# A change to a kernel

A Trainium2 kernel in raw Bass. Each change is traced through the code before it is run; then its result is given, and at the end why.

## The inputs

From the reference program:

~~~python
D_MODEL = 1024
BATCH = 1
SEQ = 512
DEPTH = 1
MLA_HEADS = 4
MLA_Q_RANK = 384
MLA_KV_RANK = 256
MLA_NOPE = 128
MLA_ROPE = 64
MLA_V = 128
ROPE_THETA = 10000.0
ATTN_BLOCK = 128
GLA_HEADS = 4
GLA_DK = 64
GLA_DV = 128
GLA_GATE_RANK = 16
GLA_GATE_NORM = 16.0
GLA_CHUNK = 64
MIX_WIDTH = MLA_HEADS * MLA_V + GLA_HEADS * GLA_DV
IN_SIZES = (MLA_Q_RANK, MLA_KV_RANK, MLA_ROPE,
            GLA_HEADS * GLA_DK, GLA_HEADS * GLA_DK, GLA_HEADS * GLA_DV,
            GLA_GATE_RANK, GLA_GATE_RANK, GLA_HEADS * GLA_DV)
IN_WIDTH = sum(IN_SIZES)
PEER_HEADS = 8
PEER_NKEYS = 128
PEER_EXPERTS = PEER_NKEYS * PEER_NKEYS
PEER_DKEY = 256
PEER_TOPK = 16
PEER_BLOCK = 128
NORM_EPS = 1e-6
kernel_name = 'hymba_mla_gla_peer_adaln_encoder'
_drawn_inputs = setup_inputs
def setup_inputs(seed: int = 0) -> dict:
    key = jax.random.key(seed)
    ks = jax.random.split(key, 32)
    L, D = DEPTH, D_MODEL
    nrm = lambda k, shape, fan: jax.random.normal(k, shape, jnp.float32) * (fan ** -0.5)
    gain = lambda k, shape: 1.0 + 0.05 * jax.random.normal(k, shape, jnp.float32)
    x = jax.random.normal(ks[0], (BATCH, SEQ, D), jnp.float32)
    c = jax.random.normal(ks[1], (BATCH, D), jnp.float32)
    offsets = jax.random.randint(ks[2], (BATCH, 1), 0, 1024, dtype=jnp.int32)
    positions = jnp.arange(SEQ, dtype=jnp.int32)[None, :] + offsets
    return {
        'x': x,
        'c': c,
        'positions': positions,
        'w_ada': 0.5 * nrm(ks[3], (L, D, 6 * D), D),
        'b_ada': 0.01 * jax.random.normal(ks[4], (L, 6 * D), jnp.float32),
        'g_pre_mix': gain(ks[5], (L, D)),
        'g_post_mix': gain(ks[6], (L, D)),
        'w_in': nrm(ks[7], (L, D, IN_WIDTH), D),
        'g_q_latent': gain(ks[8], (L, MLA_Q_RANK)),
        'w_q_up': nrm(ks[9], (L, MLA_Q_RANK, MLA_HEADS * (MLA_NOPE + MLA_ROPE)), MLA_Q_RANK),
        'g_kv_latent': gain(ks[10], (L, MLA_KV_RANK)),
        'w_kv_up': nrm(ks[11], (L, MLA_KV_RANK, MLA_HEADS * (MLA_NOPE + MLA_V)), MLA_KV_RANK),
        'w_gate_fwd': nrm(ks[12], (L, GLA_GATE_RANK, GLA_HEADS * GLA_DK), GLA_GATE_RANK),
        'b_gate_fwd': 0.1 * jax.random.normal(ks[13], (L, GLA_HEADS * GLA_DK), jnp.float32),
        'w_gate_bwd': nrm(ks[14], (L, GLA_GATE_RANK, GLA_HEADS * GLA_DK), GLA_GATE_RANK),
        'b_gate_bwd': 0.1 * jax.random.normal(ks[15], (L, GLA_HEADS * GLA_DK), jnp.float32),
        'g_gla_norm': gain(ks[16], (L, GLA_DV)),
        'w_out': nrm(ks[17], (L, MIX_WIDTH, D), MIX_WIDTH),
        'g_pre_ffn': gain(ks[18], (L, D)),
        'g_post_ffn': gain(ks[19], (L, D)),
        'w_peer_q': nrm(ks[20], (L, D, PEER_HEADS * PEER_DKEY), D),
        'sub_keys_1': nrm(ks[21], (L, PEER_NKEYS, PEER_DKEY // 2), PEER_DKEY // 2),
        'sub_keys_2': nrm(ks[22], (L, PEER_NKEYS, PEER_DKEY // 2), PEER_DKEY // 2),
        'expert_u': nrm(ks[23], (L, PEER_EXPERTS, D), D),
        'expert_v': nrm(ks[24], (L, PEER_EXPERTS, D), D),
    }
def setup_inputs(seed=0):
    import zlib
    import numpy as np
    out = dict(_drawn_inputs(seed))
    spreads = {}
    factors = {'g_q_latent': 4.312, 'g_post_ffn': 3.942}
    for name, (base, spread) in spreads.items():
        noise = np.random.default_rng([zlib.crc32(name.encode()), seed]).standard_normal(out[name].shape)
        drawn = base * np.exp(spread * noise) if base else spread * noise
        out[name] = __import__('jax').numpy.asarray(drawn.astype(out[name].dtype))
    for name, factor in factors.items():
        out[name] = (out[name] * factor).astype(out[name].dtype)
    return out
~~~

## The kernel

This version passes the check below. Parts that the changes do not touch are left out, as marked.

~~~python
import concourse.bass as bass
from concourse import mybir
from contextlib import ExitStack
P = 128
D, SEQ = 1024, 512
KD, NT = D // P, SEQ // P
Q_RANK, KV_RANK = 384, 256
MLA_H, NOPE, ROPE, DV = 4, 128, 64, 128
GLA_H, DK, CHUNK = 4, 64, 64
NCH = SEQ // CHUNK
GATE_RANK, GATE_NORM = 16, 16.0
PH, NKEYS, DKEY, TOPK = 8, 128, 256, 16
NEXP = NKEYS * NKEYS
EPS = 1e-6
THETA = 10000.0
TWO_PI = 6.283185307179586
PI_A = 6.28125
PI_B = 0.001934051513671875
PI_C = TWO_PI - PI_A - PI_B
HALF_PI = 1.5707963267948966
PI_MAX = 3.1415925
ROUND = 12582912.0
NEG = -3.0e38
N_MOD = 6 * KD
COL_B = 0
COL_GPM, COL_GQM, COL_GPF, COL_GQF = N_MOD, N_MOD + 8, N_MOD + 16, N_MOD + 24
COL_GQL = N_MOD + 32
COL_GKVL = COL_GQL + 3
COL_BG = COL_GKVL + 2
COL_GGLA = COL_BG + 4
COL_INV, COL_SIGN, COL_EPS = COL_GGLA + 1, COL_GGLA + 2, COL_GGLA + 3
NCOLS = COL_EPS + 1
SC1, SH1, GT1, SC2, SH2, GT2 = (k * KD for k in range(6))
MOD_ORDER = (1, 0, 2, 4, 3, 5)
K_ID, K_ONES, K_TRI, K_SCAN, K_IOTA = 0, P, 2 * P, 3 * P, 3 * P + SEQ
NCONST = K_IOTA + TOPK
IN_TILES = 16
IN_CHUNKS = IN_TILES + 4
CQ, CKV, KR, KRS, QG, KG, GL, RG = 0, 3, 5, 6, 7, 9, 11, 12
NB = 8
GROUP = NT * TOPK
O_COLS = 0
O_CONST = O_COLS + NCOLS + (NCOLS & 1)
O_KEYS = O_CONST + NCONST
O_X = 1280
O_SMALL = O_X + NT * D
O_UP = 5600
O_W = O_UP + 5120
O_ADA = O_W + 8 * 1024
O_H1T = O_ADA + 8192
O_LAT = O_H1T + KD * SEQ
O_KROPE = O_LAT + 5 * SEQ
O_QG = O_KROPE + SEQ
O_KG = O_QG + 2 * SEQ
O_R = O_KG + 2 * SEQ
O_VG = O_R + 4 * SEQ
O_GL = O_VG + 4 * SEQ
O_E = O_GL + SEQ
O_TAB = O_E + 7 * 1024
O_TMP = O_TAB + 2 * SEQ
O_END = O_TMP + 2 * SEQ
SBUF_WORDS = 53200
O_YACC = O_UP
O_RING = O_YACC + NT * D
O_BC = O_H1T
O_H2 = O_GL
O_H2T = O_H2 + NT * D
O_TOPK = O_H2T + KD * SEQ
O_QT = 50128
O_WQ = SBUF_WORDS - 2048
def build(nc, x_d, c_d, pos_d, ada_d, cols_d, const_d, keys_d, win_d, wqup_d, wkvup_d, wgate_d,
          wout_d, wpq_d, uv_d, out_d):
    f32, u32, i32 = mybir.dt.float32, mybir.dt.uint32, mybir.dt.int32
    ACT, ALU, AX = mybir.ActivationFunctionType, mybir.AluOpType, mybir.AxisListType
    ctx = ExitStack()
    with ctx:
        A = ctx.enter_context(nc.sbuf_tensor("arena", [P, SBUF_WORDS], f32))
        ps = ctx.enter_context(nc.psum_tensor("ps", [P, 8, 512], f32))
        def sem(name):
            return ctx.enter_context(nc.semaphore(name))
        def at(off, *shape):
            n = 1
            for s in shape:
                n *= s
            v = A[:, off:off + n]
            if len(shape) == 2:
                return v.rearrange("p (a b) -> p a b", a=shape[0])
            if len(shape) == 3:
                return v.rearrange("p (a b c) -> p a b c", a=shape[0], b=shape[1])
            return v
# ... lines 91 to 96 left out
        keys = at(O_KEYS, 2, NKEYS)
        X = at(O_X, NT, D)
        small = at(O_SMALL, 224)
        mod = small[:, 0:N_MOD]
        ss, sd, rstd = small[:, 48:52], small[:, 52:56], small[:, 56:60]
# ... lines 102 to 105 left out
        eps = cols[:, COL_EPS:COL_EPS + 1]
# ... lines 107 to 129 left out
        mixT = at(O_UP, 8, SEQ)
# ... lines 131 to 142 left out
        bcast = at(O_BC, 4, D)
        wout = at(O_W, KD, D)
        h2, h2T = at(O_H2, NT, D), at(O_H2T, KD, SEQ)
        junk = at(O_RING + NB * 2 * D, 1, D)
        yn = at(O_ADA, 2, D)
        yacc, ring = at(O_YACC, NT, D), at(O_RING, NB, 2 * D)
        wpq, qT = at(O_WQ, KD, DKEY), at(O_QT, 2, SEQ)
        fout = at(O_RING, NT, D)
        o = [O_TOPK]
        def small_buf(n):
            o[0] += n
            assert o[0] <= O_QT
            return A[:, o[0] - n:o[0]]
# ... lines 156 to 168 left out
        adot = small_buf(NT * TOPK).rearrange("p (a b) -> p a b", a=NT)
        agelu = small_buf(NT * TOPK).rearrange("p (a b) -> p a b", a=NT)
        wexp = small_buf(NT * TOPK).rearrange("p (a b) -> p a b", a=NT)
        nmx, tsum, tinv = small_buf(NT), small_buf(NT), small_buf(NT)
        onehot = at(O_KROPE, 2, TOPK, TOPK)
        dg = at(O_QG, 4, P)
        small_in, x_in, up_in = sem("small_in"), [sem(f"x_in{t}") for t in range(NT)], sem("up_in")
        ada_in, ada_used = [sem(f"ada_in{k}") for k in range(4)], sem("ada_used")
        win_in = [sem(f"win_in{k}") for k in range(8)]
        wout_in, wpq_in = sem("wout_in"), sem("wpq_in")
# ... lines 179 to 203 left out
        y_done, ssy_ready, x1_ready, ssx_ready = (sem("y_done"), sem("ssy_ready"), sem("x1_ready"),
                                                  sem("ssx_ready"))
        h2_ready, h2T_done, h2T_evac = sem("h2_ready"), sem("h2T_done"), sem("h2T_evac")
        query_done, query_evac, scores_done = sem("query_done"), sem("query_evac"), sem("scores_done")
        topk_step, topk_done, topk_exp, gates_ready = (sem("topk_step"), sem("topk_done"),
                                                       sem("topk_exp"), sem("gates_ready"))
        rows_in = [sem(f"rows_in{b}") for b in range(NB)]
        dots_done, gelu_done, weight_done, diag_ready = (sem("dots_done"), sem("gelu_done"),
                                                         sem("weight_done"), sem("diag_ready"))
        slot_summed, y_taken, y_zero = sem("slot_summed"), sem("y_taken"), sem("y_zero")
        rope_ready, tinv_done = sem("rope_ready"), sem("tinv_done")
        ssf_ready, out_ready, out_written = sem("ssf_ready"), sem("out_ready"), sem("out_written")
        def linker(eng, own):
            count = {}
            def tell(ins, s=own):
                count[s.name] = count.get(s.name, 0) + 1
                ins.then_inc(s, 1)
            def link(ins, s=own):
                tell(ins, s)
                eng.wait_ge(s, count[s.name])
            return tell, link
        def hold(eng, s, value):
            eng.wait_ge(s, value)
            if not isinstance(value, int):
                eng.nop(nofuse=True)
# ... lines 229 to 234 left out
        def wait_unit_evacuated(pe, u):
            if 4 <= u < 8:
                pe.wait_ge(up_dve, u - 3)
            else:
                pe.wait_ge(up_act, u + 1 if u < 4 else u - 3)
        block = ctx.enter_context(nc.Block())
        @block.sync
        def _(sp):
            sp.dma_start(cols, cols_d).then_inc(small_in, 16)
            sp.dma_start(const, const_d).then_inc(small_in, 16)
            sp.dma_start(craw, c_d.partition_broadcast(P)).then_inc(small_in, 16)
            sp.dma_start(pos_i.bitcast(i32), pos_d.partition_broadcast(P)).then_inc(small_in, 16)
            for t in range(NT):
                sp.dma_start(X[:, t], x_d[t * P:(t + 1) * P, :]).then_inc(x_in[t], 16)
            def load_win(n):
                if n >= 8:
                    sp.wait_ge(lat_done, n - 7)
                sp.dma_start(wring[:, n % 8], win_d[:, n, :]).then_inc(win_in[n % 8], 16)
            sp.wait_ge(ada_used, 8)
            for n in range(8):
                load_win(n)
            sp.dma_start(keys, keys_d).then_inc(up_in, 16)
            sp.dma_start(wgate[0:32], wgate_d).then_inc(up_in, 16)
            sp.dma_start(wqup, wqup_d).then_inc(up_in, 16)
            sp.dma_start(wkvup, wkvup_d).then_inc(up_in, 16)
            for n in range(8, IN_CHUNKS):
                load_win(n)
            sp.wait_ge(vg_done, NT)
            sp.wait_ge(kdec_ready, 8)
            sp.wait_ge(qdec_ready, 8)
            sp.dma_start(wout, wout_d).then_inc(wout_in, 16)
            sp.wait_ge(mix_ready, GLA_H)
            sp.dma_start(wpq, wpq_d[0]).then_inc(wpq_in, 16)
            with sp.Fori(1, PH) as h:
                sp.wait_ge(query_done, h * 2)
                sp.dma_start(wpq, wpq_d[bass.ds(h, 1)].rearrange("o p k n -> p (o k) n")).then_inc(wpq_in, 16)
            for t in range(NT):
                sp.wait_ge(out_ready, t + 1)
                sp.dma_start(out_d[t * P:(t + 1) * P, :], fout[:, t]).then_inc(out_written, 16)
            sp.wait_ge(out_written, 16 * NT)
        @block.gpsimd
        def _(pool):
            g = nc.gpsimd
            _, link = linker(pool, pool_step)
            for n in range(24):
                if n >= 4:
                    pool.wait_ge(ada_used, 2 * (n - 3))
                g.dma_start(ada[:, n % 4], ada_d[:, n, :, :]).then_inc(ada_in[n % 4], 16)
            pool.wait_ge(vg_done, NT)
            for d in range(2):
                for h in range(GLA_H):
                    r0 = 64 * (1 - h % 2)
                    link(g.memset(qdec[r0:r0 + 64, d, h], 0.0), zeros_ready)
            for i in range(4):
                pool.wait_ge(decay_ready, 2 * i + 1)
                link(g.tensor_tensor(kinv[:, i], kgT[:, i % 2], gtmp[:, 1], ALU.mult), kdec_ready)
                pool.wait_ge(decay_ready, 2 * i + 2)
                link(g.tensor_tensor(kdecT[:, i], kgT[:, i % 2], gtmp[:, 2], ALU.mult), kdec_ready)
            pool.wait_ge(pt_evac, 4 * MLA_H)
            pool.wait_ge(o_done, MLA_H)
            for i in range(4):
                link(g.memset(kdec[64:P, i, 0], 0.0), zeros2)
                link(g.memset(kdec[0:64, i, 1], 0.0), zeros2)
            pool.wait_ge(kdec_ready, 8)
            pool.wait_ge(qdec_ready, 8)
            for d in range(2):
                for h in range(GLA_H):
                    v = att[d][:, h].rearrange("p (t c) -> p t c", t=NT)
                    link(g.memset(v[0:64, :, 64:P], 0.0), zeros2)
                    link(g.memset(v[64:P, :, 0:64], 0.0), zeros2)
            for t in range(NT):
                pool.wait_ge(x1_ready, 2 * t + 2)
                link(g.tensor_tensor(h2[:, t], h2[:, t], bcast[:, 2], ALU.add), h2_ready)
            def fetch(h):
                for t in range(NT):
                    hold(pool, topk_done, 4 * h + t + 1)
                    for s in range(TOPK):
                        n = h * GROUP + t * TOPK + s
                        b = (t * TOPK + s) % NB
                        if not isinstance(h, int) or n >= NB:
                            hold(pool, slot_summed, n - NB + 1)
                        g.indirect_dma_start(
                            ring[:, b], None, uv_d,
                            bass.IndirectOffsetOnAxis(ap=eidx[:, t, s:s + 1], axis=0),
                        ).then_inc(rows_in[b], 16)
            pool.wait_ge(y_done, NT)
            for t in range(NT):
                link(g.memset(yacc[:, t], 0.0), y_zero)
            fetch(0)
            with pool.Fori(1, PH) as h:
                fetch(h)
        @block.scalar
        def _(act):
# ... lines 328 to 425 left out
                act.wait_ge(bc_done, u + 1)
                tell(a.activation(bcast[:, u // 2, (u % 2) * 512:(u % 2 + 1) * 512], ps[:, 4 + u % 4],
                                  ACT.Copy), bc_evac)
            def copy_h2T(t):
                act.wait_ge(h2T_done, t + 1)
                for j in range(2):
                    tell(a.activation(h2T[:, 4 * j:4 * j + 4, t * P:(t + 1) * P],
                                      ps[:, 2 * t + j].rearrange("p (d q) -> p d q", d=4), ACT.Copy), h2T_evac)
            for t in range(NT):
                act.wait_ge(y_done, t + 1)
                link(a.activation(junk[:, 0].rearrange("p (a b) -> p a b", a=2), ps[:, 2 * t:2 * t + 2], ACT.Square,
                                  accum_out=ss[:, t:t + 1]))
                link(a.activation(sd[:, t:t + 1], ss[:, t:t + 1], ACT.Sqrt, scale=1.0 / D, bias=eps),
                     ssy_ready)
                act.wait_ge(x1_ready, 2 * t + 1)
                link(a.activation(junk[:, 0], X[:, t], ACT.Square, accum_out=ssb[:, t:t + 1]))
                link(a.activation(sdb[:, t:t + 1], ssb[:, t:t + 1], ACT.Sqrt, scale=1.0 / D, bias=eps),
                     ssx_ready)
                if t >= 1:
                    copy_h2T(t - 1)
            copy_h2T(NT - 1)
            def copy_query(h, half):
                act.wait_ge(query_done, 2 * h + half + 1)
                if not isinstance(h, int) or h > 0:
                    act.wait_ge(scores_done, 4 * h)
                a.activation(qT[:, half], ps[:, 4 + half], ACT.Copy).then_inc(query_evac, 1)
            def exp_top(h, t):
                act.wait_ge(topk_done, 4 * h + t + 1)
                a.activation(etop[:, t], tops[:, t], ACT.Exp, bias=nmx[:, t:t + 1],
                             accum_out=tsum[:, t:t + 1]).then_inc(topk_exp, 1)
            def pair(h, t, q):
                n = h * GROUP + t * TOPK + 2 * q
                k = slice(2 * q, 2 * q + 2)
                act.wait_ge(dots_done, n + 2)
                a.activation(agelu[:, t, k], adot[:, t, k], ACT.Gelu).then_inc(gelu_done, 1)
                if q == 0:
                    act.wait_ge(gates_ready, 4 * h + t + 1)
                act.wait_ge(gelu_done, h * (GROUP // 2) + t * (TOPK // 2) + q + 1)
                for s in (2 * q, 2 * q + 1):
                    a.activation(wexp[:, t, s:s + 1], agelu[:, t, s:s + 1], ACT.Copy,
                                 scale=gates[:, t, s:s + 1]).then_inc(weight_done, 1)
                for s in (2 * q, 2 * q + 1):
                    m = h * GROUP + t * TOPK + s
                    act.wait_ge(weight_done, m + 1)
                    if not isinstance(h, int) or m >= 4:
                        act.wait_ge(slot_summed, m - 3)
                    a.activation(dg[:, s % 4], ident, ACT.Copy,
                                 scale=wexp[:, t, s:s + 1]).then_inc(diag_ready, 1)
            def weigh(h, more):
                for t in range(NT):
                    for q in range(TOPK // 2):
                        pair(h, t, q)
                        if q == 3:
                            if more and t < 2:
                                copy_query(h + 1, t)
                            if more or t < 3:
                                exp_top(h if t < 3 else h + 1, (t + 1) % NT)
            for half in range(2):
                copy_query(0, half)
            exp_top(0, 0)
            weigh(0, True)
            with act.Fori(1, PH - 1) as h:
                weigh(h, True)
            weigh(PH - 1, False)
            for t in range(NT):
                act.wait_ge(y_taken, NT * (PH - 1) + t + 1)
                link(a.activation(junk[:, 0], yacc[:, t], ACT.Square, accum_out=ss[:, t:t + 1]))
                link(a.activation(sd[:, t:t + 1], ss[:, t:t + 1], ACT.Sqrt, scale=1.0 / D, bias=eps),
                     ssf_ready)
        @block.tensor
        def _(pe):
            mm = nc.tensor.matmul
# ... lines 498 to 522 left out
            for i in range(7, IN_TILES):
                proj_tile(i)
            pe.wait_ge(up_in, 64)
            wait_tile_evacuated(pe, GL)
            pe.wait_ge(ss_read, 2)
            for i in range(4):
                mm(ps[:, 4 + i], wgate[0:32, i // 2, i % 2], glT[0:32], start=True, stop=True).then_inc(z_done, 1)
            pe.wait_ge(z_read, 4)
            for j in range(4):
# ... lines 532 to 654 left out
            for h in range(GLA_H):
                pe.wait_ge(gsq_ready, h + 1)
                mm(ps[:, 4 + h], ones, gsq[:, h % 2], start=True, stop=True).then_inc(gss_done, 1)
            for u in range(8):
                pe.wait_ge(diag_cols, u + 1)
                pe.wait_ge(gsd_ready, u % 4 + 1) if u < 4 else pe.wait_ge(bc_evac, u - 3)
                mm(ps[:, 4 + u % 4], ones, diag8[:, u], start=True, stop=True).then_inc(bc_done, 1)
            pe.wait_ge(wout_in, 16)
            pe.wait_ge(mix_ready, GLA_H)
            pe.wait_ge(bc_evac, 8)
            for t in range(NT):
                for half in range(2):
                    for k in range(KD):
                        last = mm(ps[:, 2 * t + half], mixT[:, k, t * P:(t + 1) * P],
                                  wout[:, k, half * 512:(half + 1) * 512], start=(k == 0), stop=(k == KD - 1))
                last.then_inc(y_done, 1)
            for t in range(NT):
                pe.wait_ge(h2_ready, t + 1)
                for d in range(KD):
                    last = nc.tensor.transpose(ps[:, 2 * t + d // 4, (d % 4) * P:(d % 4 + 1) * P],
                                               h2[:, t, d * P:(d + 1) * P], ident)
                last.then_inc(h2T_done, 1)
            def query(h, half):
                if half == 0:
                    pe.wait_ge(wpq_in, 16 * h + 16)
                if not isinstance(h, int) or h > 0:
                    pe.wait_ge(query_evac, 2 * h - 1 + half)
                for k in range(KD):
                    last = mm(ps[:, 4 + half], wpq[:, k, half * P:(half + 1) * P], h2T[:, k],
                              start=(k == 0), stop=(k == KD - 1))
                last.then_inc(query_done, 1)
            def key_scores(h):
                pe.wait_ge(query_evac, 2 * h + 2)
                if not isinstance(h, int) or h > 0:
                    pe.wait_ge(topk_done, 4 * h)
                for t in range(NT):
                    for half in range(2):
                        c0 = (t % 2) * 256 + half * P
                        last = mm(ps[:, 6 + t // 2, c0:c0 + P], qT[:, half, t * P:(t + 1) * P], keys[:, half],
                                  start=True, stop=True)
                    last.then_inc(scores_done, 1)
            def expert_sums(h, t):
                for s in range(TOPK):
                    n = h * GROUP + t * TOPK + s
                    pe.wait_ge(diag_ready, n + 1)
                    if s == 0 and (not isinstance(h, int) or 4 * h + t >= 2):
                        pe.wait_ge(y_taken, 4 * h + t - 1)
                    for half in range(2):
                        last = mm(ps[:, 2 * (t % 2) + half], dg[:, s % 4],
                                  ring[:, (t * TOPK + s) % NB, D + half * 512:D + (half + 1) * 512],
                                  start=(s == 0), stop=(s == TOPK - 1))
                    last.then_inc(slot_summed, 1)
            def expert_head(h, more):
                if more:
                    query(h + 1, 0)
                expert_sums(h, 0)
                if more:
                    query(h + 1, 1)
                expert_sums(h, 1)
                if more:
                    key_scores(h + 1)
                expert_sums(h, 2)
                expert_sums(h, 3)
            pe.wait_ge(h2T_evac, 2 * NT)
            pe.wait_ge(up_in, 64)
            query(0, 0)
            query(0, 1)
            key_scores(0)
            expert_head(0, True)
            with pe.Fori(1, PH - 1) as h:
                expert_head(h, True)
            expert_head(PH - 1, False)
        @block.vector
        def _(dve):
# ... lines 729 to 873 left out
                link(v.scalar_tensor_tensor(out=mixT[:, 4 + h], in0=grs[:, h % 2], scalar=cols[:, COL_GGLA:COL_GGLA + 1],
                                            in1=rT[:, h], op0=ALU.mult, op1=ALU.mult), mix_ready)
            dve.wait_ge(bc_evac, 8)
            for t in range(NT):
                dve.wait_ge(ssy_ready, t + 1)
                link(v.reciprocal(rstd[:, t:t + 1], sd[:, t:t + 1]))
                link(v.scalar_tensor_tensor(out=yn[:, t % 2].rearrange("p (a b) -> p a b", a=2),
                                            in0=ps[:, 2 * t:2 * t + 2], scalar=rstd[:, t:t + 1],
                                            in1=bcast[:, 0].rearrange("p (a b) -> p a b", a=2),
                                            op0=ALU.mult, op1=ALU.mult))
                link(v.tensor_tensor(X[:, t], X[:, t], yn[:, t % 2], ALU.add), x1_ready)
                dve.wait_ge(ssx_ready, t + 1)
                link(v.reciprocal(rstdb[:, t:t + 1], sdb[:, t:t + 1]))
                link(v.scalar_tensor_tensor(out=h2[:, t], in0=X[:, t], scalar=rstdb[:, t:t + 1], in1=bcast[:, 1],
                                            op0=ALU.mult, op1=ALU.mult), x1_ready)
            STAGES = 13
            def topk_stage(h, t, k):
                step = [2 * k]
                def link(ins, alone=False):
                    step[0] += 1
                    ins.then_inc(topk_step, 1)
                    value = (4 * h + t) * (2 * STAGES - 1) + step[0]
                    if alone:
                        hold(dve, topk_step, value)
                    else:
                        dve.wait_ge(topk_step, value)
                s = [ps[:, 6 + t // 2, (t % 2) * 256 + j * P:(t % 2) * 256 + (j + 1) * P] for j in range(2)]
                lo, hi = slice(0, 8), slice(8, 16)
                cand3 = cand.rearrange("p (a b) -> p a b", a=TOPK)
                oh = onehot.rearrange("p a k j -> p (a k) j")
                if k == 0:
                    hold(dve, scores_done, 4 * h + (t | 1) + 1)
                    link(v.max(v12[:, 0, lo], s[0]), True)
                    link(v.max(v12[:, 1, lo], s[1]), True)
                elif k == 1:
                    link(v.max_index(i12[:, 0, lo], v12[:, 0, lo], s[0]), True)
                    link(v.max_index(i12[:, 1, lo], v12[:, 1, lo], s[1]), True)
                elif k == 2:
                    link(v.match_replace(srest[:, 0], v12[:, 0, lo], s[0], NEG), True)
                    link(v.match_replace(srest[:, 1], v12[:, 1, lo], s[1], NEG), True)
                elif k == 3:
                    link(v.max(v12[:, 0, hi], srest[:, 0]), True)
                    link(v.max(v12[:, 1, hi], srest[:, 1]), True)
                elif k == 4:
                    link(v.max_index(i12[:, 0, hi], v12[:, 0, hi], srest[:, 0]), True)
                    link(v.max_index(i12[:, 1, hi], v12[:, 1, hi], srest[:, 1]))
                elif k == 5:
                    link(v.tensor_tensor(cand3, v12[:, 0].unsqueeze(2).to_broadcast([P, TOPK, TOPK]),
                                         v12[:, 1:2].to_broadcast([P, TOPK, TOPK]), ALU.add), True)
                    link(v.max(tops[:, t, lo], cand), True)
                elif k == 6:
                    link(v.max_index(posn[:, lo], tops[:, t, lo], cand), True)
                    link(v.match_replace(crest, tops[:, t, lo], cand, NEG), True)
                elif k == 7:
                    link(v.max(tops[:, t, hi], crest), True)
                    link(v.max_index(posn[:, hi], tops[:, t, hi], crest))
                elif k == 8:
                    link(v.tensor_single_scalar(pab[:, 0], posn, 4, ALU.logical_shift_right))
                    link(v.tensor_single_scalar(pab[:, 1], posn, 15, ALU.bitwise_and))
                elif k == 9:
                    link(v.tensor_copy(pabf, pab))
                    link(v.tensor_copy(i12f, i12))
                elif k == 10:
                    link(v.tensor_tensor(oh, pabf.rearrange("p a k -> p (a k)").unsqueeze(2).to_broadcast([P, 32, TOPK]),
                                         iota.unsqueeze(1).to_broadcast([P, 32, TOPK]), ALU.is_equal))
                    link(v.tensor_tensor(onehot[:, 0], onehot[:, 0], i12f[:, 0:1].to_broadcast([P, TOPK, TOPK]),
                                         ALU.mult))
                elif k == 11:
                    link(v.tensor_tensor(onehot[:, 1], onehot[:, 1], i12f[:, 1:2].to_broadcast([P, TOPK, TOPK]),
                                         ALU.mult))
                    link(v.tensor_reduce(sel.rearrange("p a k -> p (a k)"), oh, AX.X, ALU.add))
                else:
                    link(v.scalar_tensor_tensor(out=eidx[:, t], in0=sel[:, 0], scalar=float(NKEYS), in1=sel[:, 1],
                                                op0=ALU.mult, op1=ALU.add))
                    v.tensor_scalar(nmx[:, t:t + 1], tops[:, t, 0:1], -1.0, None, ALU.mult).then_inc(topk_done, 1)
            def finish_gates(h, t):
                dve.wait_ge(topk_exp, 4 * h + t + 1)
                v.reciprocal(tinv[:, t:t + 1], tsum[:, t:t + 1]).then_inc(tinv_done, 1)
                dve.wait_ge(tinv_done, 4 * h + t + 1)
                v.tensor_scalar(gates[:, t], etop[:, t], tinv[:, t:t + 1], None, ALU.mult).then_inc(gates_ready, 1)
            def take_sums(h, t):
                dve.wait_ge(slot_summed, h * GROUP + (t + 1) * TOPK)
                if not isinstance(h, int) or h > 0:
                    dve.wait_ge(y_taken, 4 * h + t - 3)
                y = yacc[:, t].rearrange("p (a b) -> p a b", a=2)
                v.tensor_tensor(y, y, ps[:, 2 * (t % 2):2 * (t % 2) + 2], ALU.add).then_inc(y_taken, 1)
            def score_experts(h, more):
                for t in range(NT):
                    ahead = (h, t + 2) if t < 2 else (h + 1, t - 2)
                    following = (h, t + 1) if t < 3 else (h + 1, 0)
                    for s in range(TOPK):
                        b = (t * TOPK + s) % NB
                        dve.wait_ge(rows_in[b], 16 * (h * (GROUP // NB) + (t * TOPK + s) // NB + 1))
                        v.tensor_tensor_reduce(out=ring[:, b, 0:D], in0=ring[:, b, 0:D], in1=h2[:, t], scale=1.0,
                                               scalar=0.0, op0=ALU.mult, op1=ALU.add,
                                               accum_out=adot[:, t, s:s + 1]).then_inc(dots_done, 1)
                        if s >= TOPK - STAGES and (more or t < 2):
                            topk_stage(*ahead, s - (TOPK - STAGES))
                        if s == 4 and t > 0:
                            take_sums(h, t - 1)
                        if s == 4 and t == 0 and not (isinstance(h, int) and h == 0):
                            take_sums(h - 1, NT - 1)
                        if s == 11 and (more or t < 3):
                            finish_gates(*following)
            for k in range(STAGES):
                topk_stage(0, 0, k)
            for k in range(STAGES):
                topk_stage(0, 1, k)
            finish_gates(0, 0)
            dve.wait_ge(y_zero, NT)
            score_experts(0, True)
            with dve.Fori(1, PH - 1) as h:
                score_experts(h, True)
            score_experts(PH - 1, False)
            take_sums(PH - 1, NT - 1)
            for t in range(NT):
                dve.wait_ge(ssf_ready, t + 1)
                link(v.reciprocal(rstd[:, t:t + 1], sd[:, t:t + 1]))
                link(v.scalar_tensor_tensor(out=fout[:, t], in0=yacc[:, t], scalar=rstd[:, t:t + 1], in1=bcast[:, 3],
                                            op0=ALU.mult, op1=ALU.mult))
                link(v.tensor_tensor(fout[:, t], fout[:, t], X[:, t], ALU.add), out_ready)
def kernel(x, c, positions, w_ada, b_ada, g_pre_mix, g_post_mix, w_in, g_q_latent, w_q_up,
           g_kv_latent, w_kv_up, w_gate_fwd, b_gate_fwd, w_gate_bwd, b_gate_bwd, g_gla_norm,
           w_out, g_pre_ffn, g_post_ffn, w_peer_q, sub_keys_1, sub_keys_2, expert_u, expert_v):
    import numpy as np
# ... lines 999 to 1024 left out
    at = np.concatenate([[0], np.cumsum(sizes)])
# ... lines 1026 to 1028 left out
    tiles = np.concatenate([cq, ckv, kr, kr, krs, krs, qg, kg, gf, gb, pad, r], 1)
    tiles = tiles.reshape(KD, P, IN_TILES, P).transpose(1, 2, 0, 3).reshape(P, IN_TILES, KD * P)
# ... lines 1031 to 1045 left out
    wpq = np.asarray(w_peer_q)[0].reshape(KD, P, PH, DKEY).transpose(2, 1, 0, 3)
    keys = np.stack([np.asarray(sub_keys_1)[0].T, np.asarray(sub_keys_2)[0].T], 1)
# ... lines 1048 to 1053 left out
    aps = [nc.dram_tensor(f"in_{k}", a.shape, mb.dt.from_np(a.dtype), kind="ExternalInput").ap()
           for k, a in ins.items()]
    out = nc.dram_tensor("out_y", (SEQ, D), mb.dt.float32, kind="ExternalOutput").ap()
# ... lines 1057 to 1060 left out
~~~

## The check

Each version is built for the chip and then run in the instruction-level simulator with its race detector on. The run must end, and the outputs must be finite and agree with the reference within bounds. A version can fail by a data race, a semaphore race, a deadlock, NaN or inf, wrong values, a read of memory that it has not written, or a refusal by the build. The simulator fills memory that was never written with NaN and refuses most reads of bytes that still belong to an earlier tile.

## Change 1, to the kernel above

~~~diff
--- before.py
+++ after.py
@@ -61,8 +61,11 @@
 O_END = O_TMP + 2 * SEQ
 SBUF_WORDS = 53200
 O_YACC = O_UP
-O_RING = O_YACC + NT * D
+O_DIAG = O_YACC + NT * D
+O_FOUT = O_W
 O_BC = O_H1T
+O_SLOTS = [(O_ADA if b < 4 else O_LAT) + (b % 4) * 2 * D for b in range(NB)]
+O_JUNK = O_LAT + 4 * 2 * D
 O_H2 = O_GL
 O_H2T = O_H2 + NT * D
 O_TOPK = O_H2T + KD * SEQ
@@ -143,11 +146,10 @@
         bcast = at(O_BC, 4, D)
         wout = at(O_W, KD, D)
         h2, h2T = at(O_H2, NT, D), at(O_H2T, KD, SEQ)
-        junk = at(O_RING + NB * 2 * D, 1, D)
-        yn = at(O_ADA, 2, D)
-        yacc, ring = at(O_YACC, NT, D), at(O_RING, NB, 2 * D)
+        junk = at(O_JUNK, 1, D)
+        yacc, ring = at(O_YACC, NT, D), [at(o, 2 * D) for o in O_SLOTS]
         wpq, qT = at(O_WQ, KD, DKEY), at(O_QT, 2, SEQ)
-        fout = at(O_RING, NT, D)
+        fout = at(O_FOUT, NT, D)
         o = [O_TOPK]
         def small_buf(n):
             o[0] += n
@@ -170,8 +172,7 @@
         agelu = small_buf(NT * TOPK).rearrange("p (a b) -> p a b", a=NT)
         wexp = small_buf(NT * TOPK).rearrange("p (a b) -> p a b", a=NT)
         nmx, tsum, tinv = small_buf(NT), small_buf(NT), small_buf(NT)
-        onehot = at(O_KROPE, 2, TOPK, TOPK)
-        dg = at(O_QG, 4, P)
+        dg, onehot = at(O_DIAG, 4, P), at(O_DIAG + 4 * P, 2, TOPK, TOPK)
         small_in, x_in, up_in = sem("small_in"), [sem(f"x_in{t}") for t in range(NT)], sem("up_in")
         ada_in, ada_used = [sem(f"ada_in{k}") for k in range(4)], sem("ada_used")
         win_in = [sem(f"win_in{k}") for k in range(8)]
@@ -211,6 +212,7 @@
         dots_done, gelu_done, weight_done, diag_ready = (sem("dots_done"), sem("gelu_done"),
                                                          sem("weight_done"), sem("diag_ready"))
         slot_summed, y_taken, y_zero = sem("slot_summed"), sem("y_taken"), sem("y_zero")
+        first_query, first_evac = sem("first_query"), sem("first_evac")
         rope_ready, tinv_done = sem("rope_ready"), sem("tinv_done")
         ssf_ready, out_ready, out_written = sem("ssf_ready"), sem("out_ready"), sem("out_written")
         def linker(eng, own):
@@ -302,24 +304,21 @@
                     v = att[d][:, h].rearrange("p (t c) -> p t c", t=NT)
                     link(g.memset(v[0:64, :, 64:P], 0.0), zeros2)
                     link(g.memset(v[64:P, :, 0:64], 0.0), zeros2)
-            for t in range(NT):
-                pool.wait_ge(x1_ready, 2 * t + 2)
-                link(g.tensor_tensor(h2[:, t], h2[:, t], bcast[:, 2], ALU.add), h2_ready)
             def fetch(h):
                 for t in range(NT):
                     hold(pool, topk_done, 4 * h + t + 1)
                     for s in range(TOPK):
                         n = h * GROUP + t * TOPK + s
                         b = (t * TOPK + s) % NB
+                        if isinstance(h, int) and n == NB:
+                            pool.wait_ge(y_done, NT)
+                            link(g.memset(yacc[:, NT - 1], 0.0), y_zero)
                         if not isinstance(h, int) or n >= NB:
                             hold(pool, slot_summed, n - NB + 1)
                         g.indirect_dma_start(
-                            ring[:, b], None, uv_d,
+                            ring[b], None, uv_d,
                             bass.IndirectOffsetOnAxis(ap=eidx[:, t, s:s + 1], axis=0),
                         ).then_inc(rows_in[b], 16)
-            pool.wait_ge(y_done, NT)
-            for t in range(NT):
-                link(g.memset(yacc[:, t], 0.0), y_zero)
             fetch(0)
             with pool.Fori(1, PH) as h:
                 fetch(h)
@@ -426,24 +425,29 @@
                 act.wait_ge(bc_done, u + 1)
                 tell(a.activation(bcast[:, u // 2, (u % 2) * 512:(u % 2 + 1) * 512], ps[:, 4 + u % 4],
                                   ACT.Copy), bc_evac)
-            def copy_h2T(t):
-                act.wait_ge(h2T_done, t + 1)
-                for j in range(2):
-                    tell(a.activation(h2T[:, 4 * j:4 * j + 4, t * P:(t + 1) * P],
-                                      ps[:, 2 * t + j].rearrange("p (d q) -> p d q", d=4), ACT.Copy), h2T_evac)
-            for t in range(NT):
+            def square_y(t):
                 act.wait_ge(y_done, t + 1)
-                link(a.activation(junk[:, 0].rearrange("p (a b) -> p a b", a=2), ps[:, 2 * t:2 * t + 2], ACT.Square,
+                b0 = 2 * (t % 2)
+                link(a.activation(junk[:, 0].rearrange("p (a b) -> p a b", a=2), ps[:, b0:b0 + 2], ACT.Square,
                                   accum_out=ss[:, t:t + 1]))
                 link(a.activation(sd[:, t:t + 1], ss[:, t:t + 1], ACT.Sqrt, scale=1.0 / D, bias=eps),
                      ssy_ready)
-                act.wait_ge(x1_ready, 2 * t + 1)
+            def square_x(t):
+                act.wait_ge(x1_ready, 2 * t + 2)
                 link(a.activation(junk[:, 0], X[:, t], ACT.Square, accum_out=ssb[:, t:t + 1]))
                 link(a.activation(sdb[:, t:t + 1], ssb[:, t:t + 1], ACT.Sqrt, scale=1.0 / D, bias=eps),
                      ssx_ready)
-                if t >= 1:
-                    copy_h2T(t - 1)
-            copy_h2T(NT - 1)
+            def copy_h2T(t):
+                act.wait_ge(h2T_done, t + 1)
+                b0 = 2 if t == 3 else 4
+                for j in range(2):
+                    tell(a.activation(h2T[:, 4 * j:4 * j + 4, t * P:(t + 1) * P],
+                                      ps[:, b0 + j].rearrange("p (d q) -> p d q", d=4), ACT.Copy), h2T_evac)
+            def copy_first_query(t):
+                act.wait_ge(first_query, t + 1)
+                for half in range(2):
+                    tell(a.activation(qT[:, half, t * P:(t + 1) * P], ps[:, 4 + half, t * P:(t + 1) * P], ACT.Copy),
+                         first_evac)
             def copy_query(h, half):
                 act.wait_ge(query_done, 2 * h + half + 1)
                 if not isinstance(h, int) or h > 0:
@@ -474,24 +478,46 @@
             def weigh(h, more):
                 for t in range(NT):
                     for q in range(TOPK // 2):
+                        first = isinstance(h, int) and h == 0 and t == 0
+                        if first and q == 4:
+                            last_tiles()
                         pair(h, t, q)
+                        if q == (5 if first else 3) and more and t < 2:
+                            copy_query(h + 1, t)
                         if q == 3:
-                            if more and t < 2:
-                                copy_query(h + 1, t)
                             if more or t < 3:
                                 exp_top(h if t < 3 else h + 1, (t + 1) % NT)
-            for half in range(2):
-                copy_query(0, half)
+                        if not more and t > 0 and q == 4:
+                            square_sums(t - 1)
+            def last_tiles():
+                square_y(3)
+                square_x(3)
+                copy_h2T(2)
+                copy_h2T(3)
+                for half in range(2):
+                    act.wait_ge(query_done, half + 1)
+                    a.activation(qT[:, half, 2 * P:], ps[:, 4 + half, 2 * P:], ACT.Copy).then_inc(query_evac, 1)
+            def square_sums(t):
+                act.wait_ge(y_taken, NT * (PH - 1) + t + 1)
+                link(a.activation(junk[:, 0], yacc[:, t], ACT.Square, accum_out=ss[:, t:t + 1]))
+                link(a.activation(sd[:, t:t + 1], ss[:, t:t + 1], ACT.Sqrt, scale=1.0 / D, bias=eps),
+                     ssf_ready)
+            square_y(0)
+            square_x(0)
+            square_y(1)
+            copy_h2T(0)
+            square_x(1)
+            copy_first_query(0)
             exp_top(0, 0)
+            square_y(2)
+            copy_h2T(1)
+            square_x(2)
+            copy_first_query(1)
             weigh(0, True)
             with act.Fori(1, PH - 1) as h:
                 weigh(h, True)
             weigh(PH - 1, False)
-            for t in range(NT):
-                act.wait_ge(y_taken, NT * (PH - 1) + t + 1)
-                link(a.activation(junk[:, 0], yacc[:, t], ACT.Square, accum_out=ss[:, t:t + 1]))
-                link(a.activation(sd[:, t:t + 1], ss[:, t:t + 1], ACT.Sqrt, scale=1.0 / D, bias=eps),
-                     ssf_ready)
+            square_sums(3)
         @block.tensor
         def _(pe):
             mm = nc.tensor.matmul
@@ -662,18 +688,48 @@
             pe.wait_ge(wout_in, 16)
             pe.wait_ge(mix_ready, GLA_H)
             pe.wait_ge(bc_evac, 8)
-            for t in range(NT):
+            def project_out(t):
+                b0 = 2 * (t % 2)
+                if t >= 2:
+                    pe.wait_ge(x1_ready, 2 * (t - 2) + 1)
                 for half in range(2):
                     for k in range(KD):
-                        last = mm(ps[:, 2 * t + half], mixT[:, k, t * P:(t + 1) * P],
+                        last = mm(ps[:, b0 + half], mixT[:, k, t * P:(t + 1) * P],
                                   wout[:, k, half * 512:(half + 1) * 512], start=(k == 0), stop=(k == KD - 1))
                 last.then_inc(y_done, 1)
-            for t in range(NT):
+            def transpose_h2(t):
                 pe.wait_ge(h2_ready, t + 1)
+                if t > 0:
+                    pe.wait_ge(first_evac, 2 * min(t, 2))
+                b0 = 2 if t == 3 else 4
                 for d in range(KD):
-                    last = nc.tensor.transpose(ps[:, 2 * t + d // 4, (d % 4) * P:(d % 4 + 1) * P],
+                    last = nc.tensor.transpose(ps[:, b0 + d // 4, (d % 4) * P:(d % 4 + 1) * P],
                                                h2[:, t, d * P:(d + 1) * P], ident)
                 last.then_inc(h2T_done, 1)
+            def first_head(t0, t1):
+                pe.wait_ge(h2T_evac, 2 * t1)
+                for half in range(2):
+                    for k in range(KD):
+                        last = mm(ps[:, 4 + half, t0 * P:t1 * P], wpq[:, k, half * P:(half + 1) * P],
+                                  h2T[:, k, t0 * P:t1 * P], start=(k == 0), stop=(k == KD - 1))
+                    if t0 == 2:
+                        last.then_inc(query_done, 1)
+                if t0 < 2:
+                    last.then_inc(first_query, 1)
+                    pe.wait_ge(first_evac, 2 * t1)
+                    if t0 == 1:
+                        pe.wait_ge(topk_done, 1)
+                    tile_scores(t0)
+                else:
+                    pe.wait_ge(query_evac, 2)
+                    tile_scores(2)
+                    tile_scores(3)
+            def tile_scores(t):
+                for half in range(2):
+                    c0 = (t % 2) * 256 + half * P
+                    last = mm(ps[:, 6 + t // 2, c0:c0 + P], qT[:, half, t * P:(t + 1) * P], keys[:, half],
+                              start=True, stop=True)
+                last.then_inc(scores_done, 1)
             def query(h, half):
                 if half == 0:
                     pe.wait_ge(wpq_in, 16 * h + 16)
@@ -688,20 +744,16 @@
                 if not isinstance(h, int) or h > 0:
                     pe.wait_ge(topk_done, 4 * h)
                 for t in range(NT):
-                    for half in range(2):
-                        c0 = (t % 2) * 256 + half * P
-                        last = mm(ps[:, 6 + t // 2, c0:c0 + P], qT[:, half, t * P:(t + 1) * P], keys[:, half],
-                                  start=True, stop=True)
-                    last.then_inc(scores_done, 1)
-            def expert_sums(h, t):
-                for s in range(TOPK):
+                    tile_scores(t)
+            def expert_sums(h, t, s0=0, s1=TOPK):
+                for s in range(s0, s1):
                     n = h * GROUP + t * TOPK + s
                     pe.wait_ge(diag_ready, n + 1)
                     if s == 0 and (not isinstance(h, int) or 4 * h + t >= 2):
                         pe.wait_ge(y_taken, 4 * h + t - 1)
                     for half in range(2):
                         last = mm(ps[:, 2 * (t % 2) + half], dg[:, s % 4],
-                                  ring[:, (t * TOPK + s) % NB, D + half * 512:D + (half + 1) * 512],
+                                  ring[(t * TOPK + s) % NB][:, D + half * 512:D + (half + 1) * 512],
                                   start=(s == 0), stop=(s == TOPK - 1))
                     last.then_inc(slot_summed, 1)
             def expert_head(h, more):
@@ -715,12 +767,27 @@
                     key_scores(h + 1)
                 expert_sums(h, 2)
                 expert_sums(h, 3)
-            pe.wait_ge(h2T_evac, 2 * NT)
-            pe.wait_ge(up_in, 64)
-            query(0, 0)
-            query(0, 1)
-            key_scores(0)
-            expert_head(0, True)
+            pe.wait_ge(wpq_in, 16)
+            project_out(0)
+            project_out(1)
+            transpose_h2(0)
+            first_head(0, 1)
+            project_out(2)
+            transpose_h2(1)
+            first_head(1, 2)
+            project_out(3)
+            pe.wait_ge(x1_ready, 5)
+            expert_sums(0, 0, 0, TOPK // 2)
+            transpose_h2(2)
+            transpose_h2(3)
+            first_head(2, 4)
+            query(1, 0)
+            expert_sums(0, 0, TOPK // 2, TOPK)
+            query(1, 1)
+            expert_sums(0, 1)
+            key_scores(1)
+            expert_sums(0, 2)
+            expert_sums(0, 3)
             with pe.Fori(1, PH - 1) as h:
                 expert_head(h, True)
             expert_head(PH - 1, False)
@@ -874,18 +941,20 @@
                 link(v.scalar_tensor_tensor(out=mixT[:, 4 + h], in0=grs[:, h % 2], scalar=cols[:, COL_GGLA:COL_GGLA + 1],
                                             in1=rT[:, h], op0=ALU.mult, op1=ALU.mult), mix_ready)
             dve.wait_ge(bc_evac, 8)
-            for t in range(NT):
+            def norms(t):
+                b0 = 2 * (t % 2)
                 dve.wait_ge(ssy_ready, t + 1)
                 link(v.reciprocal(rstd[:, t:t + 1], sd[:, t:t + 1]))
-                link(v.scalar_tensor_tensor(out=yn[:, t % 2].rearrange("p (a b) -> p a b", a=2),
-                                            in0=ps[:, 2 * t:2 * t + 2], scalar=rstd[:, t:t + 1],
+                link(v.scalar_tensor_tensor(out=h2[:, t].rearrange("p (a b) -> p a b", a=2),
+                                            in0=ps[:, b0:b0 + 2], scalar=rstd[:, t:t + 1],
                                             in1=bcast[:, 0].rearrange("p (a b) -> p a b", a=2),
-                                            op0=ALU.mult, op1=ALU.mult))
-                link(v.tensor_tensor(X[:, t], X[:, t], yn[:, t % 2], ALU.add), x1_ready)
+                                            op0=ALU.mult, op1=ALU.mult), x1_ready)
+                link(v.tensor_tensor(X[:, t], X[:, t], h2[:, t], ALU.add), x1_ready)
                 dve.wait_ge(ssx_ready, t + 1)
                 link(v.reciprocal(rstdb[:, t:t + 1], sdb[:, t:t + 1]))
                 link(v.scalar_tensor_tensor(out=h2[:, t], in0=X[:, t], scalar=rstdb[:, t:t + 1], in1=bcast[:, 1],
-                                            op0=ALU.mult, op1=ALU.mult), x1_ready)
+                                            op0=ALU.mult, op1=ALU.mult))
+                link(v.tensor_tensor(h2[:, t], h2[:, t], bcast[:, 2], ALU.add), h2_ready)
             STAGES = 13
             def topk_stage(h, t, k):
                 step = [2 * k]
@@ -902,7 +971,8 @@
                 cand3 = cand.rearrange("p (a b) -> p a b", a=TOPK)
                 oh = onehot.rearrange("p a k j -> p (a k) j")
                 if k == 0:
-                    hold(dve, scores_done, 4 * h + (t | 1) + 1)
+                    alone = isinstance(h, int) and h == 0 and t < 2
+                    hold(dve, scores_done, 4 * h + (t if alone else t | 1) + 1)
                     link(v.max(v12[:, 0, lo], s[0]), True)
                     link(v.max(v12[:, 1, lo], s[1]), True)
                 elif k == 1:
@@ -956,42 +1026,65 @@
                 if not isinstance(h, int) or h > 0:
                     dve.wait_ge(y_taken, 4 * h + t - 3)
                 y = yacc[:, t].rearrange("p (a b) -> p a b", a=2)
-                v.tensor_tensor(y, y, ps[:, 2 * (t % 2):2 * (t % 2) + 2], ALU.add).then_inc(y_taken, 1)
-            def score_experts(h, more):
-                for t in range(NT):
+                sums = ps[:, 2 * (t % 2):2 * (t % 2) + 2]
+                if isinstance(h, int) and h == 0 and t < NT - 1:
+                    v.tensor_copy(y, sums).then_inc(y_taken, 1)
+                else:
+                    v.tensor_tensor(y, y, sums, ALU.add).then_inc(y_taken, 1)
+            def dot(h, t, s):
+                b = (t * TOPK + s) % NB
+                dve.wait_ge(rows_in[b], 16 * (h * (GROUP // NB) + (t * TOPK + s) // NB + 1))
+                v.tensor_tensor_reduce(out=ring[b][:, 0:D], in0=ring[b][:, 0:D], in1=h2[:, t], scale=1.0,
+                                       scalar=0.0, op0=ALU.mult, op1=ALU.add,
+                                       accum_out=adot[:, t, s:s + 1]).then_inc(dots_done, 1)
+            def score_experts(h, more, tiles=range(NT)):
+                for t in tiles:
                     ahead = (h, t + 2) if t < 2 else (h + 1, t - 2)
                     following = (h, t + 1) if t < 3 else (h + 1, 0)
                     for s in range(TOPK):
-                        b = (t * TOPK + s) % NB
-                        dve.wait_ge(rows_in[b], 16 * (h * (GROUP // NB) + (t * TOPK + s) // NB + 1))
-                        v.tensor_tensor_reduce(out=ring[:, b, 0:D], in0=ring[:, b, 0:D], in1=h2[:, t], scale=1.0,
-                                               scalar=0.0, op0=ALU.mult, op1=ALU.add,
-                                               accum_out=adot[:, t, s:s + 1]).then_inc(dots_done, 1)
+                        dot(h, t, s)
                         if s >= TOPK - STAGES and (more or t < 2):
                             topk_stage(*ahead, s - (TOPK - STAGES))
                         if s == 4 and t > 0:
                             take_sums(h, t - 1)
-                        if s == 4 and t == 0 and not (isinstance(h, int) and h == 0):
+                        if s == 4 and t == 0:
                             take_sums(h - 1, NT - 1)
                         if s == 11 and (more or t < 3):
                             finish_gates(*following)
-            for k in range(STAGES):
-                topk_stage(0, 0, k)
-            for k in range(STAGES):
-                topk_stage(0, 1, k)
-            finish_gates(0, 0)
-            dve.wait_ge(y_zero, NT)
-            score_experts(0, True)
-            with dve.Fori(1, PH - 1) as h:
-                score_experts(h, True)
-            score_experts(PH - 1, False)
-            take_sums(PH - 1, NT - 1)
-            for t in range(NT):
+                        if s == 14 and not more and t > 0:
+                            finish(t - 1)
+            def finish(t):
                 dve.wait_ge(ssf_ready, t + 1)
                 link(v.reciprocal(rstd[:, t:t + 1], sd[:, t:t + 1]))
                 link(v.scalar_tensor_tensor(out=fout[:, t], in0=yacc[:, t], scalar=rstd[:, t:t + 1], in1=bcast[:, 3],
                                             op0=ALU.mult, op1=ALU.mult))
                 link(v.tensor_tensor(fout[:, t], fout[:, t], X[:, t], ALU.add), out_ready)
+            norms(0)
+            norms(1)
+            for k in range(STAGES):
+                topk_stage(0, 0, k)
+            norms(2)
+            finish_gates(0, 0)
+            for s in range(3):
+                dot(0, 0, s)
+            for k in range(STAGES):
+                topk_stage(0, 1, k)
+            for s in range(3, TOPK // 2):
+                dot(0, 0, s)
+            norms(3)
+            for s in range(TOPK // 2, TOPK):
+                dot(0, 0, s)
+                if s == 11:
+                    finish_gates(0, 1)
+            for k in range(STAGES):
+                topk_stage(0, 2, k)
+            dve.wait_ge(y_zero, 1)
+            score_experts(0, True, range(1, NT))
+            with dve.Fori(1, PH - 1) as h:
+                score_experts(h, True)
+            score_experts(PH - 1, False)
+            take_sums(PH - 1, NT - 1)
+            finish(3)
 def kernel(x, c, positions, w_ada, b_ada, g_pre_mix, g_post_mix, w_in, g_q_latent, w_q_up,
            g_kv_latent, w_kv_up, w_gate_fwd, b_gate_fwd, w_gate_bwd, b_gate_bwd, g_gla_norm,
            w_out, g_pre_ffn, g_post_ffn, w_peer_q, sub_keys_1, sub_keys_2, expert_u, expert_v):
~~~

### Trace

1. Hunks in order.
   - Layout: `O_DIAG`, `O_FOUT`, `O_SLOTS`, `O_JUNK` move `ring`, `junk`, `fout`, `dg`, `onehot`; `yn` goes.
   - Semaphores `first_query` and `first_evac` are new.
   - Pool: the `h2` add leaves; only `yacc[:, NT - 1]` is zeroed, at n == 8.
   - ACT: the norm loop splits into `square_y`, `square_x`, `copy_h2T`, `copy_first_query`, `last_tiles`, `square_sums`.
   - PE: `project_out` on banks 0-3, `transpose_h2` on 4,5 (tile 3 on 2,3), `first_head` on 4,5, `tile_scores` on 6,7, `expert_sums` split in halves.
   - DVE: `norms`, `take_sums` with a copy for head 0, `dot`, `finish`, and a new order.

2. Addresses in words. NCOLS = 93, so O_CONST = 94 and O_KEYS = 1006. O_UP = 5600, O_W = 10720, O_ADA = 18912, O_H1T = 27104, O_LAT = 31200, O_GL = 40416.
   - `yacc` is 5600-9696, exactly `mixT`. `dg` is 9696-10208 and `onehot` 10208-10720, ending at O_W.
   - `fout` is 10720-14816, inside `wout` (10720-18912).
   - Slots 0-3 are 18912-27104, ending at `bcast`. Slots 4-7 are 31200-39392; `junk` is 39392-40416, ending at `h2`.
   No two live buffers of the late phase overlap, and the arena does not grow.

3. Does the early gather overwrite live bytes now that Pool no longer waits `y_done` before `fetch(0)`? The old ring covered `wout`; the new slots cover neither `wout`, `mixT` nor `bcast`. The first gather holds on `topk_done` 1. DVE gets there after `bc_evac` 8 and `scores_done` 1, and PE reached those scores after `mix_ready` and `bc_evac`. Earlier readers of the latent, gate and value regions are therefore behind it. Exact tenants of O_ADA are in omitted lines; the same chain follows the mixer. `junk` is first written after `y_done` 1.

4. `yacc` over `mixT`: the Pool memset follows `pool.wait_ge(y_done, NT)`, after all projections read `mixT`. Tiles 0-2 are first written by `v.tensor_copy(y, sums)` at `slot_summed` 16, 32, 48, after `project_out(3)` in PE order. Tile 3 of head 0 is added inside the Fori by `take_sums(h - 1, NT - 1)`, so it needs zeros, and `dve.wait_ge(y_zero, 1)` supplies the order. No accumulator is read unwritten.

5. `norms` and `x1_ready`. Each tile increments twice: after the PSUM read (2t+1) and after the X add (2t+2). `square_x` waits 2t+2, so it reads the finished X. `project_out(2)` waits 1 and `project_out(3)` waits 3: banks 0,1 and 2,3 have been read by DVE, and ACT's read came earlier through `ssy_ready`. `h2` serves as scratch, then is rewritten by the same engine with `link` after each write. `h2_ready` now comes only from DVE.

6. Banks 4,5. `transpose_h2(0)` follows `bc_evac` 8. `first_head(0, 1)` waits `h2T_evac` 2, then writes columns 0-127; ACT copies them and raises `first_evac` to 2, which `transpose_h2(1)` awaits. `first_head(1, 2)` waits `h2T_evac` 4; `transpose_h2(2)` waits `first_evac` 4. `first_head(2, 4)` waits 8. `query(1, 0)` waits `query_evac` 1, and PE has already passed 2. The Trainium skill's PSUM page says start clears written bits across the bank; no other group is open in the bank at those points, so earlier columns, already copied out, lose nothing.

7. Banks 2,3 and 0,1. `transpose_h2(3)` uses 2,3 after `h2_ready` 4, later than the read of tile 3's projection. `expert_sums(0, 1)` follows `h2T_evac` 8 on PE. `expert_sums(0, 0, 0, 8)` opens banks 0,1 after `x1_ready` 5, meaning tile 2's projection was read. Between its halves only banks 2,3,4,5,7 are written, so the sums survive.

8. Banks 6,7. `topk_stage(0, 0)` holds for `scores_done` 1, and `tile_scores(1)` waits `topk_done` 1, so DVE reads and PE writes do not share bank 6. Tile 1 holds for 2. Tiles 2 and 3 use bank 7, and `t | 1` makes the hold 4. Totals stay 4 per head; `key_scores(1)` waits `topk_done` 4.

9. Deadlock, by running the queues.
   - norms(0) needs ACT square_y(0), square_x(0). norms(1)'s `ssx_ready` 2 stands behind `copy_h2T(0)`, which needs PE's transpose 0 from `h2_ready` 1: available.
   - `copy_first_query(0)` follows, then scores 1, topk(0,0), `exp_top(0, 0)`.
   - norms(2) gets square_y(2) from `project_out(2)`; square_x(2) stands behind `copy_h2T(1)`, fed by `h2_ready` 2. Then `first_evac` 4, scores 2, `project_out(3)`.
   - dots 0-2 use the eight ungated rows; topk(0,1) needs scores 2; dots 3-7 follow. ACT pairs 0-3 need dots 8 and `slot_summed` up to 4; PE has `x1_ready` 5. `exp_top(0, 1)` needs `topk_done` 2.
   - `last_tiles` then feeds norms(3), which needs no dot beyond 8. Pool at n = 8 waits `y_done` 4 and `slot_summed` 1, both reached.
   - ACT waits transposes 2,3, which need slots 0-7 summed (diagonals 1-8 are out) and `h2_ready` 4. Queries copy, scores reach 4, `query(1, 0)` runs before slots 8-15, so `copy_query(1, 0)` at q == 5 finds `query_done` 3. SP's reload opens at `query_done` 2.
   The ring of waits stays open throughout.

10. DVE continues: `finish_gates(0, 1)` at s == 11 has `topk_exp` 2; topk(0,2) has scores 4; tile 1 runs topk(0,3), tiles 2,3 run head 1. The `topk_step` formula advances 25 per tile in the sequence 0,1,2,3,4, matching the new calls. A middle head such as 3 uses the unchanged schedule.

11. Last head. DVE adds tile t-1 at s == 4; ACT at q == 4 waits `y_taken` 28+t; DVE `finish(t - 1)` at s == 14 waits `ssf_ready` t. ACT's pair 4 needs dots through s = 9, already issued, so these waits form no ring. The last calls cover tile 3. `fout` lies outside the ring still being fetched, and SP copies it after `out_ready`.

12. Names and operands: `ring[b]` is a [128, 2048] view, and its slices keep both halves. GpSimd has no PSUM operand, and the DVE instructions with a PSUM input have only one. `first_head` reads `wpq` after PE's `wpq_in` 16, and `keys` after the earlier `up_in` 64. `last_tiles`, `square_sums` and `finish` are defined before their first call.

13. No fault emerged. The riskiest access is the early gather into old mixer storage, closed by `hold(pool, topk_done, 4 * h + t + 1)`; next is PSUM reuse on banks 4,5, closed by the `first_evac` and `h2T_evac` waits. The remaining doubt is in omitted lines. The forecast is a pass.

Verdict before the run: it passes the check (chance of passing: 88 in 100).

### Result

The version passed the check.

## Why change 1 passed

A near version deadlocked:

~~~text
DeadlockException: Deadlock detected!
simulate(): machine quiescent with 8 timeline(s) still parked — deadlock:
  Core 0: PE waits for DVE, DVE waits for ACT, ACT waits for PE.
  The program has branches, so an instruction said to be still to come may never run.
  Core 0: PE is stuck at I-3578 (EventSemaphore, just before kernel.py:702): h2_ready (Sem183) is 3 and must be >= 4. DVE I-5067 (TensorTensor, kernel.py:953) would add 1, but comes 6 instructions after I-5056, where DVE is stuck.
[cut]
~~~

From that version to this one:

~~~diff
--- before.py
+++ after.py
@@ -212,5 +212,5 @@
         dots_done, gelu_done, weight_done, diag_ready = (sem("dots_done"), sem("gelu_done"),
                                                          sem("weight_done"), sem("diag_ready"))
-        slot_summed, y_taken = sem("slot_summed"), sem("y_taken")
+        slot_summed, y_taken, y_zero = sem("slot_summed"), sem("y_taken"), sem("y_zero")
         first_query, first_evac = sem("first_query"), sem("first_evac")
         rope_ready, tinv_done = sem("rope_ready"), sem("tinv_done")
@@ -311,4 +311,7 @@
                         n = h * GROUP + t * TOPK + s
                         b = (t * TOPK + s) % NB
+                        if isinstance(h, int) and n == NB:
+                            pool.wait_ge(y_done, NT)
+                            link(g.memset(yacc[:, NT - 1], 0.0), y_zero)
                         if not isinstance(h, int) or n >= NB:
                             hold(pool, slot_summed, n - NB + 1)
@@ -476,10 +479,11 @@
                 for t in range(NT):
                     for q in range(TOPK // 2):
-                        if isinstance(h, int) and h == 0 and t == 0 and q == 4:
+                        first = isinstance(h, int) and h == 0 and t == 0
+                        if first and q == 4:
                             last_tiles()
                         pair(h, t, q)
+                        if q == (5 if first else 3) and more and t < 2:
+                            copy_query(h + 1, t)
                         if q == 3:
-                            if more and t < 2:
-                                copy_query(h + 1, t)
                             if more or t < 3:
                                 exp_top(h if t < 3 else h + 1, (t + 1) % NT)
@@ -1024,5 +1028,5 @@
                 y = yacc[:, t].rearrange("p (a b) -> p a b", a=2)
                 sums = ps[:, 2 * (t % 2):2 * (t % 2) + 2]
-                if isinstance(h, int) and h == 0:
+                if isinstance(h, int) and h == 0 and t < NT - 1:
                     v.tensor_copy(y, sums).then_inc(y_taken, 1)
                 else:
@@ -1075,4 +1079,5 @@
             for k in range(STAGES):
                 topk_stage(0, 2, k)
+            dve.wait_ge(y_zero, 1)
             score_experts(0, True, range(1, NT))
             with dve.Fori(1, PH - 1) as h:
~~~

The place most likely to break is ACT's first tile of head 0. PE issues `query(1, 0)` only after `first_head(2, 4)`, which waits `h2T_evac` 8 and `query_evac` 2. Both counts are completed only in `last_tiles()`, which ACT runs at q == 4. `copy_query(1, 0)` waits `query_done` 3, and only `query(1, 0)` supplies the third increment. It must therefore follow `last_tiles()`. `if q == (5 if first else 3) and more and t < 2:` puts it after pair 5.

The diff's other hunks, with `y_zero`, are a separate repair: they zero `yacc[:, NT - 1]`, to which the Fori adds head 0's last tile, and they release none of the waits in this deadlock.

The near version called it at q == 3, before `last_tiles()`. ACT then waited for `query_done` 3 with `square_y(3)` still behind it in its queue. The message matches: PE is in `transpose_h2(3)`, with `h2_ready` 3 where 4 is needed. The missing increment is the last instruction of `norms(3)` on DVE, which is stuck at I-5056, likely at `dve.wait_ge(ssy_ready, t + 1)` with t = 3. ACT's own wait is not printed, but it follows from the code: PE is past slots 0-7, so ACT has issued eight diagonals and finished pair 3, and the next wait in its stream is `query_done` 3.

The rule comes from the code and the message: each engine runs its stream in order, so a wait whose producer needs a later instruction of the same engine never ends. At q == 5, PE can reach `query(1, 0)` with slots 0-7 alone: it needs no diagonal beyond 8.

The trace in hindsight. The forecast was right. Step 9 decided it: it ran the queues and found that "`query(1, 0)` runs before slots 8-15, so `copy_query(1, 0)` at q == 5 finds `query_done` 3". That is the order the near version lacked. Step 13 ranks the early gather and banks 4,5 as riskiest and leaves out this placement, though step 9 had closed it. The recounted addresses, waits and step totals agree with the code. Step 3 rested partly on left-out lines, the tenants of O_ADA; the pass settles that doubt for the simulator only, and a chip was not run.

To carry over. When work is deferred into the middle of an engine's loop, check that no earlier wait on that engine needs a result another engine can produce only after the deferred work; follow the semaphore count back through every queue.
